# A change to a kernel

A Trainium2 kernel in Tile for eight cores. Each change is traced through the code before it is run; then its result is given, and at the end why.

## The inputs

From the reference program:

~~~python
D_MODEL = 1024
BATCH = 1
SEQ = 512
DEPTH = 1
DEC_BATCH = 1
DEC_SEQ = 1024
PAST_LEN = 128
HEAD_DIM = 64
N_Q_HEADS = 8
N_KV_HEADS = 2
GROUP = N_Q_HEADS // N_KV_HEADS
ATTN_W = N_Q_HEADS * HEAD_DIM
KV_W = N_KV_HEADS * HEAD_DIM
POOL_WINDOWS = (2, 4, 8, 16)
POOL_CH = 128
POOL_W = POOL_CH * len(POOL_WINDOWS)
MIX_W = ATTN_W + POOL_W
IN_W = ATTN_W + 2 * KV_W + POOL_W
D_FF = 4 * D_MODEL
PLE_DIM = 256
GRID_W = 64
ROPE_THETA = 10000.0
ROPE_PAIRS = HEAD_DIM // 4
Q_BLOCK = 128
EPS = 1e-6
kernel_name = "hybrid_gqa_pool_encoder"
_drawn_inputs = setup_float32
def setup_float32(seed: int = 0) -> dict:
    key = jax.random.key(0)
    ks = jax.random.split(key, 20)
    f32 = jnp.float32
    def nrm(k, shape, scale):
        return jax.random.normal(k, shape, f32) * scale
    def gain(k, shape):
        return 1.0 + 0.05 * jax.random.normal(k, shape, f32)
    return {
        "x_prompt": nrm(ks[0], (BATCH, SEQ, D_MODEL), 1.0),
        "x_sample": nrm(ks[1], (DEC_BATCH, DEC_SEQ, D_MODEL), 1.0),
        "p_prompt": nrm(ks[2], (DEPTH, BATCH, SEQ, PLE_DIM), 1.0),
        "p_sample": nrm(ks[3], (DEPTH, DEC_BATCH, DEC_SEQ, PLE_DIM), 1.0),
        "norm_mix_g": gain(ks[4], (DEPTH, D_MODEL)),
        "w_in": nrm(ks[5], (DEPTH, D_MODEL, IN_W), D_MODEL ** -0.5),
        "q_norm_g": gain(ks[6], (DEPTH, HEAD_DIM)),
        "k_norm_g": gain(ks[7], (DEPTH, HEAD_DIM)),
        "w_pool": nrm(ks[8], (DEPTH, len(POOL_WINDOWS), POOL_CH, POOL_CH), POOL_CH ** -0.5),
        "pool_scale": gain(ks[9], (DEPTH, POOL_W)),
        "w_out": nrm(ks[10], (DEPTH, MIX_W, D_MODEL), MIX_W ** -0.5),
        "norm_mlp_g": gain(ks[11], (DEPTH, D_MODEL)),
        "w_up": nrm(ks[12], (DEPTH, D_MODEL, D_FF), D_MODEL ** -0.5),
        "w_down": nrm(ks[13], (DEPTH, D_FF, D_MODEL), D_FF ** -0.5),
        "norm_ple_g": gain(ks[14], (DEPTH, D_MODEL)),
        "w_ple_gate": nrm(ks[15], (DEPTH, D_MODEL, D_MODEL), D_MODEL ** -0.5),
        "w_ple_proj": nrm(ks[16], (DEPTH, PLE_DIM, D_MODEL), PLE_DIM ** -0.5),
        "final_norm_g": gain(ks[17], (D_MODEL,)),
    }
def setup_float32(seed=0):
    import zlib
    import numpy as np
    out = dict(_drawn_inputs(seed))
    spreads = {}
    factors = {'q_norm_g': 8.0, 'k_norm_g': 8.0, 'norm_ple_g': 24.969}
    for name, (base, spread) in spreads.items():
        noise = np.random.default_rng([zlib.crc32(name.encode()), seed]).standard_normal(out[name].shape)
        drawn = base * np.exp(spread * noise) if base else spread * noise
        out[name] = __import__('jax').numpy.asarray(drawn.astype(out[name].dtype))
    for name, factor in factors.items():
        out[name] = (out[name] * factor).astype(out[name].dtype)
    return out
def setup_inputs():
    return {k: jnp.asarray(v).astype(jnp.bfloat16) for k, v in setup_float32(0).items()}
~~~

## The kernel

This version passes the check below. Parts that the changes do not touch are left out, as marked.

~~~python
import ml_dtypes
import numpy as np
import concourse.bass as bass
from concourse import mybir
from concourse.libnrt import PhysicalAddress, get_dma_mask_from_physical, logical_to_physical_core_id
BF = mybir.dt.bfloat16
HF = mybir.dt.float16
F32 = mybir.dt.float32
ACT = mybir.ActivationFunctionType
ALU = mybir.AluOpType
AX = mybir.AxisListType
SHARD = ("core_a", "core_b", "hbm")
GROUPS = [list(range(8))]
EPS = 1e-6
# ... lines 15 to 19 left out
def _routes(arm):
    node = arm.node_id_4 & 1
    first = arm.logical - arm.logical % 8
    phys = [logical_to_physical_core_id(first + r, node, trn_type="TRN2") for r in range(8)]
# ... lines 24 to 26 left out
    for r in sorted(range(8), key=lambda r: bin(masks[r]).count("1")):
# ... lines 28 to 31 left out
        pa = PhysicalAddress.from_phys(phys[r])
        out[r] = (pa.rid, pa.pnc, m)
    return arm.logical % 8, out
def _root_routes(arm):
    node = arm.node_id_4 & 1
    first = arm.logical - arm.logical % 8
    me, root = (logical_to_physical_core_id(c, node, trn_type="TRN2") for c in (arm.logical, first))
# ... lines 39 to 43 left out
def _rope_table(T):
    t = np.arange(T)
# ... lines 46 to 48 left out
    C = np.concatenate([np.cos(ar), np.cos(ar), np.cos(ac), np.cos(ac)], 1)
    S = np.concatenate([-np.sin(ar), np.sin(ar), -np.sin(ac), np.sin(ac)], 1)
    return np.stack([C / 8, S / 8, C, S], 1).astype(np.float32)
def _pool_bands():
    B = np.zeros((8, 224, 4, 192), np.float32)
    for r in range(8):
# ... lines 55 to 61 left out
        for g in range(4):
            h = 1 << g
            for rows, base, n, T, o in ((srow, 128 * r, 128, 1024, 0), (prow, 64 * r, 64, 512, 128)):
                for i in range(n):
                    t = base + i
                    lo, hi = max(t - h, 0), min(t + h, T)
                    for s in range(lo, hi):
                        B[r, rows[s], g, o + i] += 1.0 / (hi - lo)
                    B[r, rows[t], g, o + i] -= 1.0
    return B.astype(np.float16)
def kernel(tc, ins, outs):
# ... lines 73 to 77 left out
    idh_d = nc.inline_tensor(eye.astype(np.float16), name="ident_h")
    id4_d = nc.inline_tensor(np.tile(eye[:, None, :], (1, 4, 1)).astype(ml_dtypes.bfloat16), name="ident4")
    half = np.tile(eye[:, 0:64] + eye[:, 64:128], (1, 2))
    half_d = nc.inline_tensor(half, name="half_id")
    bm = np.zeros((4, 4, 128), np.float16)
    for j in range(4):
        bm[j, j] = 1.0 / 16
    bm_d = nc.inline_tensor(bm, name="bmask")
    def manual_dep(later, earlier, why):
        tc.add_manual_dep(
            later.ins,
            earlier.ins.name,
            mybir.DependencyInfo(mybir.DependencyClass.Sync, mybir.DependencyReason.DATA),
            reason=why,
        )
    x_s = ins["x_sample"][0]
    x_p = ins["x_prompt"][0]
    from contextlib import ExitStack
    with ExitStack() as top:
        cst = top.enter_context(tc.tile_pool(name="cst", bufs=1))
        wbig = top.enter_context(tc.tile_pool(name="wbig", bufs=1))
        psA = top.enter_context(tc.tile_pool(name="psA", bufs=2, space=bass.MemoryType.PSUM))
        psB = top.enter_context(tc.tile_pool(name="psB", bufs=4, space=bass.MemoryType.PSUM))
        def tA():
            return psA.tile([128, 1024], F32, name="A", tag="A")
        def tB(shape, dt=F32):
# ... lines 104 to 109 stand in the diff
        gmlp = cst.tile([128, 8], BF, name="gmlp")
        gple = cst.tile([128, 8], BF, name="gple")
        gqk = pa.tile([128, 4, 64], BF, name="gqk")
        with nc.allow_non_contiguous_dma(reason="gains"):
            nc.scalar.dma_start(gmix[:], ins["norm_mix_g"][0].rearrange("(k p) -> p k", p=128))
        for i, nm in enumerate(("q_norm_g", "k_norm_g")):
            nc.scalar.dma_start(gqk[:, 2 * i, :], ins[nm][0:1, :].broadcast_to([128, 64]))
        pid = nc.sync.partition_id()
        xS = cst.tile([128, 1024], BF, name="xS")
        nc.sync.dma_start(xS[:], x_s[bass.ds(pid * 128, 128), :])
        xA = pa.tile([96, 1024], BF, name="xA")
        nc.sync.dma_start(xA[0:64, :], x_p[bass.ds(pid * 64, 64), :])
        gp = nc.gpsimd.partition_id()
        nc.gpsimd.dma_start(xA[64:72, :], x_s[bass.ds((gp * 128 + 128) % 1024, 8), :])
        nc.gpsimd.dma_start(xA[72:80, :], x_s[bass.ds((gp * 128 + 1016) % 1024, 8), :])
        nc.gpsimd.dma_start(xA[80:88, :], x_p[bass.ds((gp * 64 + 64) % 512, 8), :])
        nc.gpsimd.dma_start(xA[88:96, :], x_p[bass.ds((gp * 64 + 504) % 512, 8), :])
        win = wbig.tile([128, 8, 1280], BF, name="win", tag="win")
        win_r = ins["w_in"][0].rearrange("(k p) n -> p k n", p=128)
        nc.sync.dma_start(win[:, :, 512:768], win_r[:, :, 512:768])
        rope_s = pa.tile([128, 4, 64], F32, name="rope_s")
        rope_p = pa.tile([64, 4, 64], F32, name="rope_p")
        nc.sync.dma_start(rope_s[:], rope_s_d[bass.ds(pid * 128, 128)])
        nc.sync.dma_start(rope_p[:], rope_p_d[bass.ds(pid * 64, 64)])
        nc.sync.dma_start(win[:, :, 0:512], win_r[:, :, 0:512])
        nc.sync.dma_start(win[:, :, 768:1280], win_r[:, :, 768:1280])
        bS = pa.tile([128, 4, 192], HF, name="bS")
        bA = pa.tile([96, 4, 192], HF, name="bA")
        band_r = band_d[bass.ds(pid, 1)].rearrange("a p g t -> (a p) g t")
        nc.sync.dma_start(bS[:], band_r[0:128])
        nc.sync.dma_start(bA[:], band_r[128:224])
        wpool = pa.tile([128, 4, 128], BF, name="wpool")
        nc.sync.dma_start(wpool[:], ins["w_pool"][0].rearrange("g c d -> c g d"))
        pS = pa.tile([128, 256], BF, name="pS")
        pP = pa.tile([64, 256], BF, name="pP")
        nc.sync.dma_start(pS[:], ins["p_sample"][0, 0])
        nc.sync.dma_start(pP[:], ins["p_prompt"][0, 0])
        wpl = pa.tile([128, 2, 1024], BF, name="wpl")
        nc.sync.dma_start(wpl[:], ins["w_ple_proj"][0].rearrange("(k p) n -> p k n", p=128))
        ident4 = cst.tile([128, 4, 128], BF, name="ident4")
        nc.sync.dma_start(ident4[:], id4_d[:, :, :])
        ident = ident4[:, 0, :]
        bmask = cst.tile([68, 4, 128], HF, name="bmask")
        nc.sync.dma_start(bmask[64:68], bm_d[:, :, :])
        half_id = cst.tile([128, 128], F32, name="half_id")
        nc.sync.dma_start(half_id[:], half_d[:, :])
        pscale = cst.tile([128, 4], BF, name="pscale")
        with nc.allow_non_contiguous_dma(reason="gains"):
            nc.sync.dma_start(pscale[:], ins["pool_scale"][0].rearrange("(k p) -> p k", p=128))
            nc.sync.dma_start(gmlp[:], ins["norm_mlp_g"][0].rearrange("(k p) -> p k", p=128))
            nc.sync.dma_start(gple[:], ins["norm_ple_g"][0].rearrange("(k p) -> p k", p=128))
        xP = cst.tile([128, 512], BF, name="xP")
        for c in range(2):
# ... lines 163 to 183 stand in the diff
        nc.scalar.activation(junk[:, 0:512], xS[:, 0:512], ACT.Square, accum_out=ss1[:, 0:1])
        nc.vector.scalar_tensor_tensor(
# ... lines 186 to 199 stand in the diff
                nc.gpsimd.tensor_copy(gv[:, w, 1, :, c, :], gv[:, w, 0, :, 1 - c, :])
        cs = {}
# ... lines 202 to 212 stand in the diff
                    tp[:, 4 * c : 4 * c + 4, 0:n],
# ... lines 214 to 221 stand in the diff
        vp = pa.tile([64, 2, 65], BF, name="vp")
        nc.gpsimd.memset(vl[:, :, 64:65], 1.0)
# ... lines 224 to 281 stand in the diff
                pieces = [(vl, vS[:, me], cc.sems[1]), (vp, vP[me % 2 * 64 : me % 2 * 64 + 64, me // 2], cc.sems[1])]
                for src, dst, sem in [(kTl, kTall[0:64, me], cc.sems[0])] + pieces:
                    cc.remote_dma_fused(
                        [
                            bass.RemoteDMATransfer(
                                dma_engine_mask=m,
                                srcs=[bass.Src(src[:])],
                                dsts=[bass.Dst(dst, rid=rid, pnc=pnc, write_sem=sem.sem)],
                            )
                            for rid, pnc, m in routes
                        ]
                    )
            cc.wait_inc(cc.sems[0], 16, acquire=[kTall[:]], expected_ns=8000)
            cc.wait_inc(cc.sems[1], 32, acquire=[vS[:], vP[:]], expected_ns=8000)
        wout = wbig.tile([128, 8, 1024], BF, name="wout", tag="wo")
        d = nc.sync.dma_start(wout[:], ins["w_out"][0].rearrange("(k p) n -> p k n", p=128))
        manual_dep(d, last_kv, "exchange first")
        up_r = ins["w_up"][0].rearrange("(k p) n -> p k n", p=128)
        dn_r = ins["w_down"][0].rearrange("(k p) n -> p k n", p=128)
        wup, wdn = [], [None] * 4
        for j in range(4):
# ... lines 303 to 335 stand in the diff
                nc.tensor.transpose(tp[:, h, :], qn["s"][:, 4 * g + h, :], ident_h[:])
            nc.scalar.copy(qS[0:64, g, :], tp[:].rearrange("p h t -> p (h t)"))
        tp = tB([64, 8, 64], HF)
        for h in range(8):
            nc.tensor.transpose(tp[:, h, :], qn["p"][:, h, :], ident_h[0:64, 0:64])
        nc.scalar.copy(qP[0:64, :], tp[:].rearrange("p h t -> p (h t)"))
        dT = pa.tile([128, 4, 192], HF, name="dT")
        for gg in range(2):
            dps = tB([128, 2, 192])
            for g in range(2):
                c0 = (2 * gg + g) * 128
# ... lines 347 to 368 stand in the diff
            ks = list(ks)
            first = ks[0] if first is None else first
            last = ks[-1] if last is None else last
            for k in ks:
                for c in range(2):
                    if S:
                        out, o, n = psS[:, c * 512 : (c + 1) * 512], 0, 128
                    else:
                        out, o, n = psP[c * 64 : (c + 1) * 64, :], 128, 64
                    nc.tensor.matmul(
                        out,
                        actT[:, k, o : o + n],
                        wt(k)[:, c * 512 : (c + 1) * 512],
                        start=k == first,
                        stop=k == last,
                    )
# ... lines 385 to 395 stand in the diff
        nmP = pa.tile([128, 4], BF, name="nmP")
        onS = pa.tile([128, 512], BF, name="onS")
        onP = pa.tile([128, 4, 64], BF, name="onP")
        id_all = ident4[:].rearrange("p a b -> p (a b)")
        bm_all = bmask[64:68].rearrange("p a b -> p (a b)")
        def max_s(h):
            g = h // 4
            sc = tA()
# ... lines 404 to 411 stand in the diff
            nc.vector.tensor_reduce(nmS[:, h : h + 1], sc[:], AX.X, ALU.max, negate=True)
# ... lines 413 to 419 stand in the diff
            rb = tB([128, 512])
            nc.tensor.matmul(rb[64:68, :], nm, id_all, start=True, stop=True)
            nc.vector.tensor_tensor(dst, rb[64:68, :], bm_all, ALU.mult)
        def finish_heads(o4, n, dst, nm):
            rec = pa.tile([128, n], F32, name="rec" + nm)
            nc.vector.reciprocal(rec[:], o4[:, :, 64])
            nc.vector.tensor_tensor(dst, o4[:, :, 0:64], rec[:].unsqueeze(2).to_broadcast([128, n, 64]), ALU.mult)
        def probs(sT):
            pe = pa.tile([128, 512], BF, name="pe", tag="pe", bufs=5)
            nc.scalar.activation(pe[:], sT[:], ACT.Exp)
# ... lines 430 to 436 stand in the diff
                nc.tensor.matmul(
                    o4[:, h, :],
                    pe[:, h * 128 : (h + 1) * 128],
                    vS[:, r, g, :],
                    start=r == 0 and h == 0,
                    stop=r == 7,
                    skip_group_check=True,
                )
        def scores_p(b):
            sT = tB([128, 512])
# ... lines 447 to 454 stand in the diff
            return probs(sT)
        def mix_p(o4, b, pe):
            for i in range(4):
                nc.tensor.matmul(
                    o4[:, i, :],
                    pe[:, i * 128 : (i + 1) * 128],
                    vP[:, b, i // 2, :],
                    start=b == 0 and i == 0,
# ... lines 463 to 472 stand in the diff
            max_s(4)
            augment(nmS[:, 0:4], qS[64:68, 0, :])
            o4 = tB([128, 4, 65])
            pes = [scores_s(0, 0), scores_s(0, 1)]
            for r in range(8):
                if r < 6:
                    if r % 2 == 0:
                        max_s(5 + r // 2)
                    pes.append(scores_s(0, r + 2))
                elif r == 6:
                    augment(nmS[:, 4:8], qS[64:68, 1, :])
                    nxt = [scores_s(1, 0)]
                else:
                    nxt.append(scores_s(1, 1))
                mix_s(o4, 0, r, pes[r])
            finish_heads(o4, 4, onS[:, 0:256].rearrange("p (h d) -> p h d", h=4), "s0")
            o4 = tB([128, 4, 65])
            pes = nxt
            for r in range(8):
                if r < 6:
                    if r < 4:
                        max_p(r)
                    pes.append(scores_s(1, r + 2))
                elif r == 6:
                    augment(nmP[:], qP[64:68, :])
                    nxt = [scores_p(0)]
                else:
                    nxt.append(scores_p(1))
                mix_s(o4, 1, r, pes[r])
            finish_heads(o4, 4, onS[:, 256:512].rearrange("p (h d) -> p h d", h=4), "s1")
# ... lines 503 to 515 stand in the diff
        mix_p(o4, 1, nxt[1])
        token_major(wo_k, oT, [6, 7], True, False, psS=ops, first=4, last=3)
        mix_p(o4, 2, nxt[2])
# ... lines 519 to 559 stand in the diff
                    tp[:, :, c * 64 : (c + 1) * 64],
# ... lines 561 to 572 stand in the diff
            ps = tB([128, per, n])
            for j in range(per):
                f = f0 + j
                for k in range(8):
                    nc.tensor.matmul(
                        ps[:, j, :],
                        wup[f // 8][:, k, f % 8 * 128 : f % 8 * 128 + 128],
                        mT[:, k, lo : lo + n],
                        start=k == 0,
                        stop=k == 7,
                    )
            t = lt.tile([128, per, n], BF, name="relu", tag="relu", bufs=3)
            nc.scalar.activation(t[:], ps[:], ACT.Relu)
            nc.vector.tensor_tensor(rT[:, f0 : f0 + per, lo : lo + n], t[:], t[:], ALU.mult)
# ... lines 587 to 593 stand in the diff
        nc.sync.dma_start(wgt[:], ins["w_ple_gate"][0].rearrange("(k p) n -> p k n", p=128))
        fg = lt.tile([128, 1024], BF, name="fg")
        fgP = lt.tile([128, 512], BF, name="fgP")
        nc.sync.dma_start(fg[:], ins["final_norm_g"][:].unsqueeze(0).broadcast_to([128, 1024]))
        for c in range(2):
            nc.sync.dma_start(
                fgP[c * 64 : (c + 1) * 64, :],
                ins["final_norm_g"][c * 512 : (c + 1) * 512].unsqueeze(0).broadcast_to([64, 512]),
            )
# ... lines 603 to 630 stand in the diff
                sends = [(src[:], dst[:, me], root)]
                if me:
                    sends += [(src[0:16, j : j + 8], dst[0:16, me, j : j + 8], own) for j in (0, 8, 16, 24)]
                for a, b, (rid, pnc, m) in sends:
                    cc.remote_dma_fused(
                        [
                            bass.RemoteDMATransfer(
                                dma_engine_mask=m,
                                srcs=[bass.Src(a)],
                                dsts=[bass.Dst(b, rid=rid, pnc=pnc, write_sem=sem.sem)],
                            )
# ... lines 642 to 656 stand in the diff
                nc.tensor.matmul(
                    gS[:, c * 512 : (c + 1) * 512],
                    nT[:, k, 0:128],
                    wgt[:, k, c * 512 : (c + 1) * 512],
# ... lines 661 to 676 stand in the diff
            nc.sync.dma_start(ys.rearrange("(r p) f -> p r f", p=128), recS[:])
            for c in range(2):
                nc.sync.dma_start(
                    yp.rearrange("(r t) f -> t r f", t=64)[:, :, c * 512 : (c + 1) * 512],
                    recP[c * 64 : (c + 1) * 64],
                )
~~~

## The check

Each version is built for the chip and then run in the instruction-level simulator with its race detector on. The run must end, and the outputs must be finite and agree with the reference within bounds. A version can fail by a data race, a semaphore race, a deadlock, NaN or inf, wrong values, a read of memory that it has not written, or a refusal by the build. The simulator fills memory that was never written with NaN and refuses most reads of bytes that still belong to an earlier tile. Tile gives a tile its slot at its first write; tiles of one tag take their slots in the order in which the code first writes them, while other ready work may be reordered; a deadlock over slots is found when the kernel is built.

## Change 1, to the kernel above

~~~diff
--- before.py
+++ after.py
@@ -104,6 +104,16 @@
             return psB.tile(shape, dt, name="B", tag="B")
         ph = ExitStack()
         pa = ph.enter_context(tc.tile_pool(name="pa", bufs=1))
+        order = top.enter_context(
+            tc.manual_schedule(
+                engines={
+                    mybir.EngineType.PE,
+                    mybir.EngineType.DVE,
+                    mybir.EngineType.Activation,
+                    mybir.EngineType.SP,
+                }
+            )
+        )
         ident_h = cst.tile([128, 128], HF, name="ident_h")
         nc.scalar.dma_start(ident_h[:], idh_d[:, :])
         gmix = cst.tile([128, 8], BF, name="gmix")
@@ -163,21 +173,26 @@
             nc.sync.dma_start(xP[c * 64 : (c + 1) * 64, :], x_p[bass.ds(pid * 64, 64), c * 512 : (c + 1) * 512])
         mhalf = cst.tile([128, 8], F32, name="mhalf")
         nc.gpsimd.memset(mhalf[:], -0.5)
-        def rstd_of(pool, ss, n, w, D, name):
+        minv = cst.tile([128, 1], F32, name="minv")
+        nc.gpsimd.memset(minv[:], -1.0)
+        def power(pool, ss, n, w, scale, eps, exps, name):
             v = pool.tile([n, w], F32, name=name + "_v")
-            nc.vector.tensor_scalar(v[:], ss, 1.0 / D, EPS, op0=ALU.mult, op1=ALU.add)
+            nc.vector.tensor_scalar(v[:], ss, scale, eps, op0=ALU.mult, op1=ALU.add)
             r = pool.tile([n, w], F32, name=name + "_r")
-            nc.gpsimd.tensor_tensor(r[:], v[:], mhalf[0:n, 0:w], ALU.pow)
+            nc.gpsimd.tensor_tensor(r[:], v[:], exps[0:n, 0:w], ALU.pow)
             return r
-        kTall = pa.tile([68, 8, 2, 192], HF, name="kTall")
+        kTall = pa.tile([128, 8, 2, 192], HF, name="kTall")
+        kP = pa.tile([128, 2, 512], HF, name="kP")
+        qS = pa.tile([128, 2, 512], HF, name="qS")
+        qP = pa.tile([128, 512], HF, name="qP")
         aT = pa.tile([128, 8, 224], HF, name="aT")
         warm = pa.tile([128, 512], HF, name="warm")
         nc.vector.memset(warm[:], 0.0)
         wps = tA()
         for _ in range(12):
             nc.tensor.matmul(wps[:, 0:512], warm[:, 0:128], warm[:], start=True, stop=True)
-        nc.vector.memset(kTall[64:68], 16.0)
-        junk = pa.tile([128, 1024], BF, name="junk", tag="junk")
+        nc.vector.memset(kTall[64:128], 16.0)
+        junk = pa.tile([128, 1024], BF, name="junk")
         ss1 = pa.tile([128, 4], F32, name="ss1")
         xnS = pa.tile([128, 1024], HF, name="xnS")
         xnA = pa.tile([96, 1024], HF, name="xnA")
@@ -186,14 +201,17 @@
             junk[:, 512:1024], xS[:, 512:1024], 1.0, xS[:, 512:1024], op0=ALU.mult, op1=ALU.mult, accum_out=ss1[:, 1:2]
         )
         nc.vector.tensor_add(ss1[:, 0:1], ss1[:, 0:1], ss1[:, 1:2])
-        rS = rstd_of(pa, ss1[:, 0:1], 128, 1, 1024, "n1s")
-        nc.vector.tensor_scalar(xnS[:], xS[:], rS[:, 0:1], None, op0=ALU.mult)
+        rS = power(pa, ss1[:, 0:1], 128, 1, 1.0 / 1024, EPS, mhalf, "n1s")
         rA = pa.tile([96, 2], F32, name="rA")
-        for lo, hi in ((0, 64), (64, 96)):
+        def rows_rstd(lo, hi):
             nc.scalar.activation(junk[lo:hi], xA[lo:hi], ACT.Square, accum_out=ss1[lo:hi, 2:3])
             nc.vector.tensor_scalar(rA[lo:hi, 0:1], ss1[lo:hi, 2:3], 1.0 / 1024, EPS, op0=ALU.mult, op1=ALU.add)
             nc.gpsimd.tensor_tensor(rA[lo:hi, 1:2], rA[lo:hi, 0:1], mhalf[lo:hi, 0:1], ALU.pow)
+        def rows_scale(lo, hi):
             nc.vector.tensor_scalar(xnA[lo:hi], xA[lo:hi], rA[lo:hi, 1:2], None, op0=ALU.mult)
+        rows_rstd(0, 64)
+        nc.vector.tensor_scalar(xnS[:], xS[:], rS[:, 0:1], None, op0=ALU.mult)
+        rows_scale(0, 64)
         gv = gqk[:].rearrange("p (w b) (h c i) -> p w b h c i", b=2, h=2, c=2)
         for w in range(2):
             for c in range(2):
@@ -202,11 +220,15 @@
         for nm, tb, n in (("s", rope_s, 128), ("p", rope_p, 64)):
             nc.gpsimd.tensor_tensor(tb[:], tb[:], gqk[0:n], ALU.mult)
             cs[nm] = tb
-        def transpose_gain(src, n, dst, g, dt=BF, p0=0):
+        nc.gpsimd.memset(qS[64:128], 0.0)
+        nc.gpsimd.memset(qP[64:128], 0.0)
+        def transposed(src, n, dt=BF, p0=0):
             tp = tB([128, 8, 128], dt)
             idt = (ident if dt == BF else ident_h[:])[p0:, p0:]
             for k in range(8):
                 nc.tensor.transpose(tp[:, k, 0:n], src[:, k * 128 : (k + 1) * 128], idt[0:n, 0:n])
+            return tp
+        def gained(tp, n, dst, g):
             for c in range(2):
                 nc.vector.tensor_tensor(
                     dst[:, 4 * c : 4 * c + 4, :],
@@ -214,8 +236,10 @@
                     g[:, 4 * c : 4 * c + 4].unsqueeze(2).to_broadcast([128, 4, n]),
                     ALU.mult,
                 )
-        transpose_gain(xnS[:], 128, aT[:, :, 0:128], gmix, HF)
-        transpose_gain(xnA[0:64], 64, aT[:, :, 128:192], gmix, HF)
+        tpS = transposed(xnS[:], 128, HF)
+        gained(tpS, 128, aT[:, :, 0:128], gmix)
+        tpP = transposed(xnA[0:64], 64, HF)
+        gained(tpP, 64, aT[:, :, 128:192], gmix)
         tok = {"s": (0, 128), "p": (128, 64)}
         kTl = pa.tile([64, 2, 192], HF, name="kTl")
         vl = pa.tile([128, 2, 65], BF, name="vl")
@@ -224,58 +248,78 @@
         nc.gpsimd.memset(vp[:, :, 64:65], 1.0)
         vS = pa.tile([128, 8, 2, 65], BF, name="vS")
         vP = pa.tile([128, 4, 2, 65], BF, name="vP")
-        def rope(nm, ps, H, which, n, out):
-            C = cs[nm][:, 2 * which, :]
-            S = cs[nm][:, 2 * which + 1, :].rearrange("p (h c i) -> p h c i", h=2, c=2)
-            key = "%s%d" % (nm, which)
-            sq = pa.tile([n, H, 64], F32, name="sq" + key, tag="sq%d" % which)
-            nc.scalar.activation(sq[:], ps.rearrange("p (h d) -> p h d", h=H), ACT.Square)
-            ss = pa.tile([n, H], F32, name="ss" + key)
-            nc.vector.tensor_reduce(ss[:], sq[:], AX.X, ALU.add)
-            r = rstd_of(pa, ss[:], n, H, 64, "r" + key)
-            t1 = pa.tile([n, H, 64], F32, name="t1" + key, tag="t1%d" % which)
-            t2 = pa.tile([n, H, 64], F32, name="t2" + key, tag="t2%d" % which)
-            nc.vector.tensor_tensor(
-                t1[:], ps.rearrange("p (h d) -> p h d", h=H), C.unsqueeze(1).to_broadcast([n, H, 64]), ALU.mult
-            )
-            p4 = ps.rearrange("p (h e c i) -> p h e c i", h=H, e=2, c=2)
-            t4 = t2[:].rearrange("p h (e c i) -> p h e c i", e=2, c=2)
-            for c in range(2):
+        class Rope:
+            def __init__(self, nm, ps, H, which, n, out):
+                self.nm, self.ps, self.H, self.which, self.n, self.out = nm, ps, H, which, n, out
+                self.key = "%s%d" % (nm, which)
+                self.sq = pa.tile([n, H, 64], F32, name="sq" + self.key, tag="sq%d" % which)
+                self.t1 = pa.tile([n, H, 64], F32, name="t1" + self.key, tag="t1%d" % which)
+                self.t2 = pa.tile([n, H, 64], F32, name="t2" + self.key, tag="t2%d" % which)
+            def square(self):
+                nc.scalar.activation(self.sq[:], self.ps.rearrange("p (h d) -> p h d", h=self.H), ACT.Square)
+            def turn(self):
+                n, H, ps, t2 = self.n, self.H, self.ps, self.t2
+                C = cs[self.nm][:, 2 * self.which, :]
+                S = cs[self.nm][:, 2 * self.which + 1, :].rearrange("p (h c i) -> p h c i", h=2, c=2)
                 nc.vector.tensor_tensor(
-                    t4[:, :, :, c, :],
-                    p4[:, :, :, 1 - c, :],
-                    S[:, :, c, :].unsqueeze(1).to_broadcast([n, H, 2, 16]),
-                    ALU.mult,
-                )
-            nc.vector.tensor_add(t1[:], t1[:], t2[:])
-            nc.vector.tensor_tensor(out, t1[:], r[:].unsqueeze(2).to_broadcast([n, H, 64]), ALU.mult)
-        kvs, kns = {}, {}
-        for nm in ("s", "p"):
+                    self.t1[:], ps.rearrange("p (h d) -> p h d", h=H), C.unsqueeze(1).to_broadcast([n, H, 64]), ALU.mult
+                )
+                p4 = ps.rearrange("p (h e c i) -> p h e c i", h=H, e=2, c=2)
+                t4 = t2[:].rearrange("p h (e c i) -> p h e c i", e=2, c=2)
+                for c in range(2):
+                    nc.vector.tensor_tensor(
+                        t4[:, :, :, c, :],
+                        p4[:, :, :, 1 - c, :],
+                        S[:, :, c, :].unsqueeze(1).to_broadcast([n, H, 2, 16]),
+                        ALU.mult,
+                    )
+            def rstd(self):
+                ss = pa.tile([self.n, self.H], F32, name="ss" + self.key)
+                nc.vector.tensor_reduce(ss[:], self.sq[:], AX.X, ALU.add)
+                self.r = power(pa, ss[:], self.n, self.H, 1.0 / 64, EPS, mhalf, "r" + self.key)
+            def add(self):
+                nc.vector.tensor_add(self.t1[:], self.t1[:], self.t2[:])
+            def scale(self):
+                nc.vector.tensor_tensor(
+                    self.out, self.t1[:], self.r[:].unsqueeze(2).to_broadcast([self.n, self.H, 64]), ALU.mult
+                )
+        kvs, kns, qps, qn = {}, {}, {}, {}
+        def kv_proj(nm):
             o, n = tok[nm]
             kv = kvs[nm] = tB([n, 256])
             for k in range(8):
                 nc.tensor.matmul(kv[:], aT[:, k, o : o + n], win[:, k, 512:768], start=k == 0, stop=k == 7)
             kns[nm] = pa.tile([n, 2, 64], HF, name="kn" + nm)
-            rope(nm, kv[:, 0:128], 2, 1, n, kns[nm][:])
+            rp = Rope(nm, kv[:, 0:128], 2, 1, n, kns[nm][:])
+            rp.square()
             nc.scalar.copy(
                 (vl if nm == "s" else vp)[:, :, 0:64], kv[:, 128:256].rearrange("p (g d) -> p g d", g=2)
             )
-        qps = tA()
+            return rp
         def q_proj(nm):
             o, n = tok[nm]
-            c0 = 0 if nm == "s" else 512
+            qp = qps[nm] = tA()
             for k in range(8):
-                nc.tensor.matmul(
-                    qps[0:n, c0 : c0 + 512], aT[:, k, o : o + n], win[:, k, 0:512], start=k == 0, stop=k == 7
-                )
-        q_proj("s")
+                nc.tensor.matmul(qp[0:n, 0:512], aT[:, k, o : o + n], win[:, k, 0:512], start=k == 0, stop=k == 7)
+            qn[nm] = pa.tile([n, 8, 64], HF, name="qn" + nm)
+            return Rope(nm, qp[0:n, 0:512], 8, 0, n, qn[nm][:])
+        ks = kv_proj("s")
+        kp = kv_proj("p")
+        ks.turn()
+        ks.rstd()
+        ks.add()
+        kp.turn()
+        ks.scale()
+        kp.rstd()
+        kp.add()
+        kp.scale()
+        qs = q_proj("s")
         tp = tB([64, 2, 192], HF)
         for nm in ("s", "p"):
             o, n = tok[nm]
             for g in range(2):
                 nc.tensor.transpose(tp[:, g, o : o + n], kns[nm][:, g, :], ident_h[0:n, 0:n])
         last_kv = nc.scalar.copy(kTl[:], tp[:])
-        q_proj("p")
         with tc.collective(replica_groups=GROUPS, shared_outs=[kTall[:], vS[:], vP[:]], sems=2) as cc:
             for arm in tc.SwitchCoreId([mybir.EngineType.Pool], n=256):
                 me, routes = _routes(arm)
@@ -303,33 +347,45 @@
             wup.append(wbig.tile([128, 8, 1024], BF, name="wup%d" % j, tag="up%d" % j))
             for c in range(2):
                 a, b = c * 512, (c + 1) * 512
-                d = nc.sync.dma_start(wup[j][:, :, a:b], up_r[:, :, j * 1024 + a : j * 1024 + b])
-                manual_dep(d, last_kv, "exchange first")
+                nc.sync.dma_start(wup[j][:, :, a:b], up_r[:, :, j * 1024 + a : j * 1024 + b])
         def load_down(j, pool, tag):
             t = wdn[j] = pool.tile([128, 8, 1024], BF, name="wdn%d" % j, tag=tag)
             for c in range(2):
-                d = nc.sync.dma_start(t[:, 4 * c : 4 * c + 4, :], dn_r[:, j * 8 + 4 * c : j * 8 + 4 * c + 4, :])
-                manual_dep(d, last_kv, "exchange first")
-        for j, tag in ((0, "win"), (1, "dn0"), (2, "dn1")):
+                nc.sync.dma_start(t[:, 4 * c : 4 * c + 4, :], dn_r[:, j * 8 + 4 * c : j * 8 + 4 * c + 4, :])
+        for j, tag in ((0, "dn0"), (1, "dn1"), (2, "win")):
             load_down(j, wbig, tag)
         wdn_k = lambda k: wdn[k // 8][:, k % 8, :]
-        qS = pa.tile([68, 2, 512], HF, name="qS")
-        qP = pa.tile([68, 512], HF, name="qP")
-        qn = {}
-        for nm in ("s", "p"):
-            o, n = tok[nm]
-            c0 = 0 if nm == "s" else 512
-            qn[nm] = pa.tile([n, 8, 64], HF, name="qn" + nm)
-            rope(nm, qps[0:n, c0 : c0 + 512], 8, 0, n, qn[nm][:])
-        transpose_gain(xnA[64:96], 32, aT[:, :, 192:224], gmix, HF, 64)
         oT = cst.tile([128, 8, 192], BF, name="oT")
         uS = pa.tile([128, 512], HF, name="uS")
         uA = pa.tile([96, 512], HF, name="uA")
-        for u, o, n in ((uS, 0, 128), (uA, 128, 96)):
+        qp_ = q_proj("p")
+        qs.square()
+        qs.turn()
+        rows_rstd(64, 96)
+        rows_scale(64, 96)
+        tpH = transposed(xnA[64:96], 32, HF, 64)
+        gained(tpH, 32, aT[:, :, 192:224], gmix)
+        qs.rstd()
+        qs.add()
+        qp_.square()
+        def u_proj(u, o, n):
             up_ = tB([n, 512])
             for k in range(8):
                 nc.tensor.matmul(up_[:], aT[:, k, o : o + n], win[:, k, 768:1280], start=k == 0, stop=k == 7)
             nc.scalar.copy(u[:], up_[:])
+        u_proj(uS, 0, 128)
+        qs.scale()
+        qp_.turn()
+        qp_.rstd()
+        qp_.add()
+        qp_.scale()
+        u_proj(uA, 128, 96)
+        pT = pa.tile([128, 2, 192], BF, name="pT")
+        tpp = tB([128, 2, 192], BF)
+        for k in range(2):
+            nc.tensor.transpose(tpp[:, k, 0:128], pS[:, k * 128 : (k + 1) * 128], ident)
+            nc.tensor.transpose(tpp[:, k, 128:192], pP[:, k * 128 : (k + 1) * 128], ident[0:64, 0:64])
+        nc.scalar.copy(pT[:], tpp[:])
         for g in range(2):
             tp = tB([64, 4, 128], HF)
             for h in range(4):
@@ -347,22 +403,6 @@
                 nc.tensor.matmul(dps[:, g, :], uS[:, c0 : c0 + 128], bS[:, 2 * gg + g, :], start=True, stop=False)
                 nc.tensor.matmul(dps[:, g, :], uA[:, c0 : c0 + 128], bA[:, 2 * gg + g, :], start=False, stop=True)
             nc.scalar.copy(dT[:, 2 * gg : 2 * gg + 2, :], dps[:])
-        for gg in range(2):
-            yp = tB([128, 2, 192])
-            for g in range(2):
-                nc.tensor.matmul(yp[:, g, :], wpool[:, 2 * gg + g, :], dT[:, 2 * gg + g, :], start=True, stop=True)
-            nc.vector.tensor_tensor(
-                oT[:, 4 + 2 * gg : 6 + 2 * gg, :],
-                yp[:],
-                pscale[:, 2 * gg : 2 * gg + 2].unsqueeze(2).to_broadcast([128, 2, 192]),
-                ALU.mult,
-            )
-        pT = pa.tile([128, 2, 192], BF, name="pT")
-        tpp = tB([128, 2, 192], BF)
-        for k in range(2):
-            nc.tensor.transpose(tpp[:, k, 0:128], pS[:, k * 128 : (k + 1) * 128], ident)
-            nc.tensor.transpose(tpp[:, k, 128:192], pP[:, k * 128 : (k + 1) * 128], ident[0:64, 0:64])
-        nc.scalar.copy(pT[:], tpp[:])
         pleS = cst.tile([128, 1024], F32, name="pleS")
         pleP = cst.tile([128, 512], F32, name="pleP")
         def token_major(wt, actT, ks, S, P, psS=None, psP=None, first=None, last=None):
@@ -385,11 +425,20 @@
         pl = tA()
         token_major(lambda k: wpl[:, k, :], pT, range(2), True, False, psS=pl)
         nc.scalar.activation(pleS[:], pl[:], ACT.Copy, scale=0.5)
+        for gg in range(2):
+            yp = tB([128, 2, 192])
+            for g in range(2):
+                nc.tensor.matmul(yp[:, g, :], wpool[:, 2 * gg + g, :], dT[:, 2 * gg + g, :], start=True, stop=True)
+            nc.vector.tensor_tensor(
+                oT[:, 4 + 2 * gg : 6 + 2 * gg, :],
+                yp[:],
+                pscale[:, 2 * gg : 2 * gg + 2].unsqueeze(2).to_broadcast([128, 2, 192]),
+                ALU.mult,
+            )
         pl2 = tB([128, 512])
         token_major(lambda k: wpl[:, k, :], pT, range(2), False, True, psP=pl2)
         nc.scalar.activation(pleP[:], pl2[:], ACT.Copy, scale=0.5)
-        kP = pa.tile([68, 2, 512], HF, name="kP")
-        nc.vector.tensor_copy(
+        nc.gpsimd.tensor_copy(
             kP[:].rearrange("p g (r t) -> p g r t", r=8), kTall[:, :, :, 128:192].rearrange("p r g t -> p g r t")
         )
         nmS = pa.tile([128, 8], BF, name="nmS")
@@ -404,8 +453,8 @@
             for c in range(2):
                 nc.tensor.matmul(
                     sc[:, c * 512 : (c + 1) * 512],
-                    qS[0:64, g, (h % 4) * 128 : (h % 4 + 1) * 128],
-                    kTall[0:64, 4 * c : 4 * c + 4, g, 0:128],
+                    qS[:, g, (h % 4) * 128 : (h % 4 + 1) * 128],
+                    kTall[:, 4 * c : 4 * c + 4, g, 0:128],
                     start=True,
                     stop=True,
                 )
@@ -413,7 +462,7 @@
         def max_p(i):
             sc = tA()
             nc.tensor.matmul(
-                sc[:, 0:512], qP[0:64, i * 128 : (i + 1) * 128], kP[0:64, i // 2, :], start=True, stop=True
+                sc[:, 0:512], qP[:, i * 128 : (i + 1) * 128], kP[:, i // 2, :], start=True, stop=True
             )
             nc.vector.tensor_reduce(nmP[:, i : i + 1], sc[:, 0:512], AX.X, ALU.max, negate=True)
         def augment(nm, dst):
@@ -430,7 +479,7 @@
             return pe
         def scores_s(g, r):
             sT = tB([128, 512])
-            nc.tensor.matmul(sT[:], kTall[0:68, r, g, 0:128], qS[0:68, g, :], start=True, stop=True)
+            nc.tensor.matmul(sT[:], kTall[:, r, g, 0:128], qS[:, g, :], start=True, stop=True)
             return probs(sT)
         def mix_s(o4, g, r, pe):
             for h in range(4):
@@ -447,8 +496,8 @@
             for g in range(2):
                 nc.tensor.matmul(
                     sT[:, g * 256 : (g + 1) * 256],
-                    kP[0:68, g, b * 128 : (b + 1) * 128],
-                    qP[0:68, g * 256 : (g + 1) * 256],
+                    kP[:, g, b * 128 : (b + 1) * 128],
+                    qP[:, g * 256 : (g + 1) * 256],
                     start=True,
                     stop=True,
                 )
@@ -463,10 +512,6 @@
                     stop=b == 3,
                     skip_group_check=True,
                 )
-        order = ExitStack()
-        order.enter_context(
-            tc.manual_schedule(engines={mybir.EngineType.PE, mybir.EngineType.DVE, mybir.EngineType.Activation})
-        )
         with nc.allow_low_precision(reason="row max rounded to bf16, the same in numerator and denominator"):
             for h in range(4):
                 max_s(h)
@@ -503,13 +548,11 @@
         wo_k = lambda k: wout[:, k, :]
         ops = tA()
         to = tB([128, 4, 128], BF)
-        for k in range(2):
-            nc.tensor.transpose(to[:, k, :], onS[:, k * 128 : (k + 1) * 128], ident)
         o4 = tB([128, 4, 65])
         token_major(wo_k, oT, [4, 5], True, False, psS=ops, first=4, last=3)
         nxt.append(scores_p(2))
         mix_p(o4, 0, nxt[0])
-        for k in range(2, 4):
+        for k in range(4):
             nc.tensor.transpose(to[:, k, :], onS[:, k * 128 : (k + 1) * 128], ident)
         nc.vector.tensor_copy(oT[:, 0:4, 0:128], to[:])
         nxt.append(scores_p(3))
@@ -519,41 +562,36 @@
         mix_p(o4, 3, nxt[3])
         finish_heads(o4, 4, onP[:], "p")
         token_major(wo_k, oT, range(4), True, False, psS=ops, first=4)
+        opp = tB([128, 512])
+        token_major(wo_k, oT, [4, 5, 6, 7], False, True, psP=opp, last=3)
         to = tB([64, 4, 128], BF)
         for i in range(4):
             nc.tensor.transpose(to[:, i, :], onP[:, i, :], ident)
         nc.scalar.copy(oT[0:64, 0:4, 128:192], to[:, :, 0:64])
         nc.scalar.copy(oT[64:128, 0:4, 128:192], to[:, :, 64:128])
-        opp = tB([128, 512])
-        token_major(wo_k, oT, [4, 5, 6, 7, 0, 1, 2, 3], False, True, psP=opp)
-        order.close()
         ph.close()
         lt = top.enter_context(tc.tile_pool(name="lt", bufs=1, reuse_waits="tile"))
         load_down(3, lt, "dn3")
         hS = lt.tile([128, 1024], F32, name="hS")
         hP = lt.tile([128, 512], F32, name="hP")
-        def rstd_rows(h, w, prompt, nm):
+        mS = lt.tile([128, 1024], BF, name="mS", tag="mS")
+        mP = lt.tile([128, 512], BF, name="mP", tag="mP")
+        mT = lt.tile([128, 8, 192], BF, name="mT", tag="T")
+        def square_rows(h, w, nm):
             jk = lt.tile([128, w], BF, name="jk", tag="jk%d" % w)
             ss = lt.tile([128, 1], F32, name="ss" + nm)
             nc.scalar.activation(jk[:], h, ACT.Square, accum_out=ss[:])
-            if not prompt:
-                return rstd_of(lt, ss[:], 128, 1, 1024, nm)
+            return ss
+        def both_halves(ss):
             tot = tB([128, 1])
             nc.tensor.matmul(tot[:], half_id[:], ss[:], start=True, stop=True)
-            return rstd_of(lt, tot[:], 128, 1, 1024, nm)
-        def normed(h, prompt, nm):
-            w = 512 if prompt else 1024
-            r = rstd_rows(h, w, prompt, nm)
-            m = lt.tile([128, w], BF, name="m" + nm, tag="m%d" % w)
-            nc.vector.tensor_scalar(m[:], h, r[:, 0:1], None, op0=ALU.mult)
-            return m
-        def to_T(m, prompt, dst, g):
-            if not prompt:
-                transpose_gain(m[:], 128, dst[:, :, 0:128], g)
-                return
+            return tot
+        def transposed_p(m):
             tp = tB([128, 4, 128], BF)
             for k in range(4):
                 nc.tensor.transpose(tp[:, k, :], m[:, k * 128 : (k + 1) * 128], ident)
+            return tp
+        def gained_p(tp, dst, g):
             for c in range(2):
                 nc.vector.tensor_tensor(
                     dst[:, 4 * c : 4 * c + 4, 128:192],
@@ -561,12 +599,17 @@
                     g[:, 4 * c : 4 * c + 4].unsqueeze(2).to_broadcast([128, 4, 64]),
                     ALU.mult,
                 )
-        mT = lt.tile([128, 8, 192], BF, name="mT", tag="T")
+        for c in range(2):
+            s = slice(c * 512, (c + 1) * 512)
+            nc.vector.tensor_add(mS[:, s], ops[:, s], xS[:, s])
+        token_major(wo_k, oT, range(4), False, True, psP=opp, first=4)
+        tp = transposed(mS[:], 128)
+        gained(tp, 128, mT[:, :, 0:128], gmlp)
+        nc.vector.tensor_add(mP[:], opp[:], xP[:])
         nc.vector.tensor_add(hS[:], ops[:], xS[:])
-        mS = normed(hS[:], False, "n2s")
+        ssS = square_rows(hS[:], 1024, "n2s")
         nc.vector.tensor_add(hP[:], opp[:], xP[:])
-        to_T(mS, False, mT, gmlp)
-        mP = normed(hP[:], True, "n2p")
+        ssP = square_rows(hP[:], 512, "n2p")
         rT = lt.tile([128, 32, 192], BF, name="rT")
         def up(lo, n, f0):
             per = 512 // n
@@ -587,7 +630,11 @@
         for f0 in range(0, 32, 4):
             up(0, 128, f0)
             if f0 == 0:
-                to_T(mP, True, mT, gmlp)
+                tpP2 = transposed_p(mP)
+                gained_p(tpP2, mT, gmlp)
+                r2S = power(lt, ssS[:], 128, 1, 1.0 / 1024, EPS, minv, "n2s")
+                totP = both_halves(ssP)
+                r2P = power(lt, totP[:], 128, 1, 1.0 / 1024, EPS, minv, "n2p")
         for f0 in range(0, 32, 8):
             up(128, 64, f0)
         wgt = wbig.tile([128, 8, 1024], BF, name="wgt", tag="wo")
@@ -603,28 +650,13 @@
         recS = wbig.tile([128, 8, 1024], BF, name="recS", tag="up0")
         recP = wbig.tile([128, 8, 512], BF, name="recP", tag="up1")
         nT = lt.tile([128, 8, 192], BF, name="nT", tag="T")
-        oS = lt.tile([128, 1024], BF, name="oS", tag="m1024")
-        oP = lt.tile([128, 512], BF, name="oP", tag="m512")
-        def finish(h, prompt, ps, ple, gain, out, nm):
-            w = 512 if prompt else 1024
-            nc.vector.tensor_add(h, h, ple)
-            th = lt.tile([128, w], F32, name="th" + nm)
-            ss = lt.tile([128, w // 512], F32, name="ss" + nm)
-            jk = lt.tile([128, w], BF, name="jk", tag="jk%d" % w)
-            for c in range(w // 512):
-                s = slice(c * 512, (c + 1) * 512)
-                nc.scalar.activation(th[:, s], ps[:, s], ACT.Tanh, scale=0.5)
-                nc.vector.tensor_mul(th[:, s], th[:, s], ple[:, s])
-                nc.vector.tensor_add(h[:, s], h[:, s], th[:, s])
-                nc.scalar.activation(jk[:, s], h[:, s], ACT.Square, accum_out=ss[:, c : c + 1])
-            if prompt:
-                tot = tB([128, 1])
-                nc.tensor.matmul(tot[:], half_id[:], ss[:], start=True, stop=True)
-                r = rstd_of(lt, tot[:], 128, 1, 1024, nm)
-            else:
-                nc.vector.tensor_add(ss[:, 0:1], ss[:, 0:1], ss[:, 1:2])
-                r = rstd_of(lt, ss[:, 0:1], 128, 1, 1024, nm)
-            nc.vector.scalar_tensor_tensor(out, h, r[:, 0:1], gain, op0=ALU.mult, op1=ALU.mult)
+        nS = lt.tile([128, 1024], BF, name="nS", tag="mS")
+        nP = lt.tile([128, 512], BF, name="nP", tag="mP")
+        oS = lt.tile([128, 1024], BF, name="oS")
+        oP = lt.tile([128, 512], BF, name="oP")
+        thS = lt.tile([128, 1024], F32, name="thS")
+        thP = lt.tile([128, 512], F32, name="thP")
+        ssF = lt.tile([128, 3], F32, name="ssF")
         def send(cc, src, dst, sem):
             for arm in tc.SwitchCoreId([mybir.EngineType.Pool], n=256):
                 me, root, own = _root_routes(arm)
@@ -642,15 +674,27 @@
                         ]
                     )
             cc.wait_inc(sem, 64, acquire=[dst[:]])
+        def gate(h, th, ps, ple, r, s, ss):
+            jk = lt.tile([128, 512], BF, name="jk", tag="jk512")
+            nc.scalar.activation(th[:, s], ps[:, s], ACT.Tanh, scale=r)
+            nc.vector.tensor_mul(th[:, s], th[:, s], ple[:, s])
+            nc.vector.tensor_add(h[:, s], h[:, s], th[:, s])
+            nc.scalar.activation(jk[:], h[:, s], ACT.Square, accum_out=ss)
+        L, R = slice(0, 512), slice(512, 1024)
         wg_k = lambda k: wgt[:, k, :]
         dS = tA()
         token_major(wdn_k, rT, range(32), True, False, psS=dS)
-        nc.vector.tensor_add(hS[:], dS[:], hS[:])
-        nS = normed(hS[:], False, "n3s")
+        for s in (L, R):
+            nc.vector.scalar_tensor_tensor(nS[:, s], dS[:, s], r2S[:, 0:1], hS[:, s], op0=ALU.mult, op1=ALU.add)
         dP = tB([128, 512])
-        token_major(wdn_k, rT, range(16), False, True, psP=dP, last=31)
-        to_T(nS, False, nT, gple)
-        token_major(wdn_k, rT, range(16, 20), False, True, psP=dP, first=0, last=31)
+        token_major(wdn_k, rT, range(12), False, True, psP=dP, last=31)
+        tp = transposed(nS[:], 128)
+        gained(tp, 128, nT[:, :, 0:128], gple)
+        nc.vector.scalar_tensor_tensor(hS[:], dS[:], r2S[:, 0:1], hS[:], op0=ALU.mult, op1=ALU.add)
+        ss3S = square_rows(hS[:], 1024, "n3s")
+        r3S = power(lt, ss3S[:], 128, 1, 4.0 / 1024, 4 * EPS, mhalf, "n3s")
+        nc.vector.tensor_add(hS[:], hS[:], pleS[:])
+        token_major(wdn_k, rT, range(12, 18), False, True, psP=dP, first=0, last=31)
         gS = tA()
         for c in range(2):
             for k in range(8):
@@ -661,16 +705,27 @@
                     start=k == 0,
                     stop=k == 7,
                 )
-        token_major(wdn_k, rT, range(20, 32), False, True, psP=dP, first=0)
-        finish(hS[:], False, gS[:], pleS[:], fg[:], oS[:], "n4s")
+            gate(hS, thS, gS, pleS, r3S[:, 0:1], (L, R)[c], ssF[:, c : c + 1])
+        token_major(wdn_k, rT, range(18, 32), False, True, psP=dP, first=0)
+        nc.vector.tensor_add(ssF[:, 0:1], ssF[:, 0:1], ssF[:, 1:2])
+        r4S = power(lt, ssF[:, 0:1], 128, 1, 1.0 / 1024, EPS, mhalf, "n4s")
+        nc.vector.scalar_tensor_tensor(oS[:], hS[:], r4S[:, 0:1], fg[:], op0=ALU.mult, op1=ALU.mult)
         with tc.collective(replica_groups=GROUPS, shared_outs=[recS[:], recP[:]], sems=2) as cc:
             send(cc, oS, recS, cc.sems[0])
-            nc.vector.tensor_add(hP[:], dP[:], hP[:])
-            nP = normed(hP[:], True, "n3p")
-            to_T(nP, True, nT, gple)
+            nc.vector.scalar_tensor_tensor(nP[:], dP[:], r2P[:, 0:1], hP[:], op0=ALU.mult, op1=ALU.add)
+            tp = transposed_p(nP)
+            gained_p(tp, nT, gple)
+            nc.vector.scalar_tensor_tensor(hP[:], dP[:], r2P[:, 0:1], hP[:], op0=ALU.mult, op1=ALU.add)
+            ss3P = square_rows(hP[:], 512, "n3p")
+            tot = both_halves(ss3P)
+            r3P = power(lt, tot[:], 128, 1, 4.0 / 1024, 4 * EPS, mhalf, "n3p")
+            nc.vector.tensor_add(hP[:], hP[:], pleP[:])
             gP = tB([128, 512])
             token_major(wg_k, nT, range(8), False, True, psP=gP)
-            finish(hP[:], True, gP[:], pleP[:], fgP[:], oP[:], "n4p")
+            gate(hP, thP, gP, pleP, r3P[:, 0:1], L, ssF[:, 2:3])
+            tot = both_halves(ssF[:, 2:3])
+            r4P = power(lt, tot[:], 128, 1, 1.0 / 1024, EPS, mhalf, "n4p")
+            nc.vector.scalar_tensor_tensor(oP[:], hP[:], r4P[:, 0:1], fgP[:], op0=ALU.mult, op1=ALU.mult)
             send(cc, oP, recP, cc.sems[1])
         yp, ys = outs[0][0], outs[1][0]
         with tc.If(pid == 0):
~~~

### Trace

1. The hunks in order.
- `order`: `tc.manual_schedule` over PE, DVE, Activation and SP now opens at the top; it was opened before attention, without SP, and closed before `ph.close()`.
- `rstd_of` becomes `power`; `minv` is added; `kTall`, `kP`, `qS`, `qP` grow to 128 partitions; `memset(kTall[64:128], 16.0)`.
- The xA norm is split into `rows_rstd` and `rows_scale`.
- `qS[64:128]` and `qP[64:128]` are zeroed on GpSimd; `transpose_gain` is split in two.
- `rope` becomes class `Rope`, with tags `sq%d`, `t1%d`, `t2%d`; the k stages of "s" and "p" are interleaved; each q projection gets its own `tA()`.
- The `wup` and `wdn` loads lose `manual_dep`; `wdn[2]` now takes tag "win".
- The q, u and pT work is reordered; the pool projection follows `pl`; the kP copy moves to GpSimd.
- Attention contracts over 128 rows; the `to` transposes and `opp` move.
- The MLP uses un-normalised rows, with the exponent -1 scale applied after the down product; the gate and final norm are rewritten.

2. Wider scores. `memset(kTall[64:128], 16.0)` fills rows 64 to 127, and the exchange writes `kTall[0:64, me]`. `qS[64:128]` is zero until `augment` writes 64:68. Does a `max_s` ever see an augmented group? Group 0 is augmented after `max_s(0..3)` and `max_s(4)`, which reads group 1. Heads 5, 6, 7 come at r = 0, 2, 4, and `augment(nmS[:, 4:8], qS[64:68, 1, :])` at r = 6. All four `max_p` precede the qP augment. Rows 68 to 127 add 16 × 0. The kP copy takes all 128 partitions, SBUF to SBUF, which GpSimd may do. The values hold.

3. The MLP algebra. Relu squared is homogeneous of degree two, so un-normalised input calls for a factor rstd squared, which is (mean + eps)^-1. That is what `minv` with `ALU.pow` gives, and `r2S` multiplies `dS`. For the gate, `4.0/1024, 4*EPS` to the power -0.5 equals rstd/2, matching `scale=0.5` in the removed Tanh. `pleS` is already halved. The algebra agrees.

4. SP in order. `wout` waits on `last_kv` through `manual_dep`; the `wup` and `wdn` loads queue behind it on SP. The last early load, `wdn[2]` into "win", waits for `u_proj(uA, ...)`, the last reader of `win`. Does that reader need anything later on SP? Its inputs aT, rope tables and `win` were all loaded earlier, so no cycle starts here.

5. PSUM. psA has two slots: wps, qps s, then qps p, which reuses wps's slot after its matmuls. psB has four: tpS, tpP, kv s, kv p; the k transpose `tp` needs tpS back, released by `gained(tpS, ...)`, which is early in DVE's order. No cycle among the banks in this stretch.

6. The rope tiles, `sq` first. `pa` has `bufs=1`. For k, `which` is 1 for both "s" and "p", so `tag="sq%d"`, `"t1%d"`, `"t2%d"` give sq1, t11, t21, one slot each, shared by ks and kp. ACT's order is ks.square, vl copy, kp.square, vp copy. kp.square first-writes sq1's second tile and must wait for `nc.vector.tensor_reduce(ss[:], self.sq[:], ...)` of ks.rstd. DVE reaches that after gained S, gained P and ks.turn, none of which needs kp.square. It resolves, because the two sides are on different engines.

7. The same question for t11. The order as written:
`ks.turn()`, `ks.rstd()`, `ks.add()`, `kp.turn()`, `ks.scale()`, `kp.rstd()`, `kp.add()`, `kp.scale()`.
- `ks.turn` first-writes `self.t1` of ks: the only t11 slot is taken. Its two further multiplies write ks's t2, taking t21.
- `ks.rstd` reduces on DVE, then sends pow to GpSimd.
- `ks.add` does `nc.vector.tensor_add(self.t1[:], self.t1[:], self.t2[:])`, the last access to ks's t2, so t21 is free.
- `kp.turn` begins with a `nc.vector.tensor_tensor` into kp's t1, the second t11 tile. It needs ks's t1 released.
- `ks.scale` reads `self.t1[:].unsqueeze`-free as `self.out, self.t1[:], self.r[:]...`; this is the last accessor of ks's t1, and it stands after kp.turn.

Both instructions are DVE. A release depends on all accessors of the tile, so kp.turn waits for ks.scale.

8. Could DVE run ks.scale first? Left to the scheduler, kp.turn would merely be unready and ks.scale, ready once the pow is done, could go ahead. But the diff puts `mybir.EngineType.DVE` into a `tc.manual_schedule` entered before any of this, and the removed `order.close()` leaves it open to the end. Under a schedule that keeps DVE in written order, kp.turn heads the queue and ks.scale sits behind it. kp.turn waits for a slot that only ks.scale frees: a cycle with one engine in it, independent of timing.

9. Is there a second slot? Tile calls in `Rope.__init__` give no `bufs=`, unlike `probs` with `bufs=5`, and `pa` is opened with `bufs=1`. The different shapes, 128 and 64 partitions, do not split a tag. The old `rope` ran each stage to its end for "s" before "p", so its written order carried no such overlap.

10. The q pair, tags sq0, t10, t20: `qs.scale()` precedes `qp_.turn()`, and `qp_.square()` on ACT follows the reduce of `qs.rstd()`. That order closes, so only the k pair overlaps.

11. Later sharing, briefly. `nT` on tag "T" follows mT's last reader, the up products. `nS` on "mS" follows the mS transposes. `jk` on "jk512" is written only on ACT, in order. Nothing there comes ahead of step 7.

12. Weighing. The values and the wider operands hold up where traced. The t11 slot cycle is certain under the written DVE order and is met early, in scheduling, before any simulation. The forecast is a deadlock over slots found when the kernel is built; the remaining doubt lies in how strictly the manual schedule holds DVE.

Verdict before the run: it deadlocks (chance of passing: 6 in 100).

### Result

The version deadlocked.

~~~text
concourse.bass_interp.DeadlockException: Deadlock detected!
Tile t1p1_270 (needed by I-284, InstTensorTensor from kernel.py::264) is waiting for a slot of tag 't11' of pool 'pa' (bufs=1); all of that tag's slots are held by t1s1_255.
If the tiles on a line above must be live at the same time, raise bufs= for their tag or give some of them another tag.
Core 0, ins I-285, InstTensorTensor from kernel.py::270 deadlocked waiting for instruction I-284, InstTensorTensor from kernel.py::264 to start in instruction I-285
Core 0, ins I-286, InstTensorTensor from kernel.py::270 deadlocked waiting for instruction I-285, InstTensorTensor from kernel.py::270 to start in instruction I-286
Core 0, ins I-286, InstTensorTensor from kernel.py::270 deadlocked waiting for instruction I-284, InstTensorTensor from kernel.py::264 to start in instruction I-286
Core 0, ins I-287, InstTensorTensor from kernel.py::283 deadlocked waiting for instruction I-286, InstTensorTensor from kernel.py::270 to start in instruction I-287
Core 0, ins I-289, InstTensorReduce from kernel.py::278 deadlocked waiting for instruction I-287, InstTensorTensor from kernel.py::283 to start in instruction I-289
Core 0, ins I-291, InstTensorScalarPtr from kernel.py::180 deadlocked waiting for instruction I-289, InstTensorReduce from kernel.py::278 to complete in instruction I-291
Core 0, ins I-293, InstTensorTensor from kernel.py::182 deadlocked waiting for instruction I-291, InstTensorScalarPtr from kernel.py::180 to complete in instruction I-293
Core 0, ins I-294, InstTensorTensor from kernel.py::281 deadlocked waiting for instruction I-285, InstTensorTensor from kernel.py::270 to complete in instruction I-294
Core 0, ins I-294, InstTensorTensor from kernel.py::281 deadlocked waiting for instruction I-284, InstTensorTensor from kernel.py::264 to complete in instruction I-294
Core 0, ins I-294, InstTensorTensor from kernels/kernel
~~~

## Trying a fix

Step 7 of the trace already found this: t1p1_270 is the t1 tile of kp, t1s1_255 that of ks. I-284 (line 264) opens kp.turn; I-287 (line 283) is ks.scale, held behind it on DVE. ks.scale has to precede kp.turn; reordering needs no second slot.

~~~diff
--- before.py
+++ after.py
@@ -309,7 +309,7 @@
         ks.rstd()
         ks.add()
+        kp.rstd()
+        ks.scale()
         kp.turn()
-        ks.scale()
-        kp.rstd()
         kp.add()
         kp.scale()
~~~

kp.rstd touches only sq1 and its own small tiles, so it can run while t11 is held; ks.scale then frees t11 before kp.turn writes it, and ks.add has already freed t21. kp.square needs only the earlier reduce of ks.rstd. SBUF use does not grow. The q pair already closes. The risk is a second fault hidden by this one, in the later ordered part or the tail collective. Chance of passing: 77 in 100.

The patched version passed the check.

The run confirms that the written order of `ks.scale()` and `kp.turn()` was the fault, and no hidden second fault appeared; the patched version was not run on a chip. The patch cures it. It gives up `kp.turn()` as work before `ks.scale()`, though `kp.rstd()` now stands there. "touches only sq1" omits the read of `mhalf`; "needs only the earlier reduce" omits the kv projection. Of the two calls placed ahead of `kp.turn()`, only `ks.scale()` is needed for the cure.

## Why change 1 failed

The rule that decides the case is Tile's: a tile gets its slot at its first write, and the slot is released only after all accessors of the tile that holds it. The message confirms it by naming the tile that waits and the tile that holds the slot. The wait becomes a cycle because the manual schedule keeps `ks.scale()`, the last accessor of the held tile, behind `kp.turn()` on DVE.

Before the change, `rope` ran each instance to its last multiply before the next began, and the manual schedule opened only before attention. Either would have kept these lines from this cycle.

On a chip. The build stops while the instructions are being ordered, so no program exists and nothing reaches a chip.

The trace in hindsight. The forecast was right. Step 7 found the pair and step 8 the rule that fixes DVE's order.

Step 7 misquotes one line: "reads `self.t1[:].unsqueeze`-free" is not in the code, which reads `self.out, self.t1[:], self.r[:].unsqueeze(2)`. The access to t1 is real, so the finding stands. Step 4 counts the rope tables among the inputs of `u_proj(uA, ...)` and says that aT was loaded; its matmuls read only aT, which DVE writes, and `win`. Its conclusion does not depend on this. Step 6's closing reason, that the two sides are on different engines, is not enough alone; what closes it is that the DVE reduce needs nothing from `kp.square()`. Step 10's "That order closes" holds.

Step 12's doubt about how strictly the manual schedule holds DVE is settled by the first result: I-285, I-286 and I-287 each wait for the DVE multiply before them to start. The algebra of steps 2 and 3 could not be tested by the failing version; the patched version ran it and agreed with the reference within the bounds.

To carry over. When stages of two instances are interleaved under a manual schedule, take each shared tag whose slots are all held and check that no accessor of the tile whose slot must be freed has to wait for the later tile's first write, for example through the fixed order of an engine or through data, across engines too. If one does, change the order or give the tag another slot.
